# A change to a kernel

A Trainium2 kernel in raw Bass. Each change is traced through the code before it is run; then its result is given, and at the end why.

## The inputs

From the reference program:

~~~python
D_MODEL = 1024
BATCH = 1
SEQ = 256
DEPTH = 2
NORM_EPS = 1e-6
GLA_HEADS = 4
GLA_DV = D_MODEL // 8
GLA_DK = GLA_DV // 2
GLA_LOWRANK = 16
GLA_TAU = 16.0
GLA_CHUNK = 64
NSA_HEADS = 8
NSA_KV_GROUPS = 2
NSA_HEAD_DIM = D_MODEL // 16
CMP_BLOCK = 32
CMP_STRIDE = 16
CMP_HIDDEN = 4 * NSA_HEAD_DIM
SEL_BLOCK = 64
N_SELECT = 8
WINDOW = 512
Q_BLOCK = 128
D_INNER = 2 * D_MODEL
SSM_HEAD_DIM = 64
SSM_HEADS = D_INNER // SSM_HEAD_DIM
SSM_GROUPS = 4
SSM_STATE = 128
CONV_K = 4
SSM_CHUNK = 64
CONV_CH = D_INNER + 2 * SSM_GROUPS * SSM_STATE
FFN_DENSE = ((8 * D_MODEL // 3 + 127) // 128) * 128
N_EXPERTS = 8
TOP_K = 2
FFN_EXPERT = 7 * D_MODEL // 2
N_EVEN = (DEPTH + 1) // 2
N_ODD = DEPTH // 2
HYB_SPLITS = (GLA_HEADS * GLA_DK, GLA_HEADS * GLA_DK, GLA_HEADS * GLA_DV, GLA_LOWRANK, GLA_HEADS * GLA_DV,
              NSA_HEADS * NSA_HEAD_DIM, 6 * NSA_KV_GROUPS * NSA_HEAD_DIM, 3 * NSA_HEADS)
HYB_IN = sum(HYB_SPLITS)
SSM_SPLITS = (D_INNER, CONV_CH, SSM_HEADS)
def setup_inputs(seed=0):
    out = dict(first_inputs(seed))
    for name, value in second_inputs(seed + 1).items():
        if name != "x":
            out[name + "_2"] = value
    return out
def setup_inputs(seed=0):
    import zlib
    import numpy as np
    out = dict(_drawn_inputs(seed))
    spreads = {}
    factors = {'gla_gk_bias': 5.784,
     'gla_out_norm': 2.71,
     'nsa_cmp_pe': 5.432,
     'dense_mod_b': 3.024,
     'ssm_conv_b': 5.208,
     'ssm_d': 3.36,
     'moe_mod_b': 2.785,
     'norm1_g_2': 3.643,
     'ev_conv_b_2': 8.0,
     'ev_ln_g_2': 7.684,
     'ev_ln_b_2': 8.0,
     'ev_lq1_2': 6.696,
     'ev_lk1_2': 8.0,
     'ev_lq2_2': 8.0,
     'ev_lk2_2': 8.0,
     'ev_subln_g_2': 6.443,
     'od_hy_short_b_2': 8.0,
     'od_hy_b1_2': 8.0,
     'od_hy_freq1_2': 8.0,
     'od_hy_b2_2': 8.0,
     'od_hy_freq2_2': 8.0,
     'od_dn_alog_f_2': 8.0,
     'od_dn_dtb_f_2': 6.907,
     'od_dn_dtb_b_2': 3.666,
     'od_dn_norm_g_2': 8.0}
    for name, (base, spread) in spreads.items():
        noise = np.random.default_rng([zlib.crc32(name.encode()), seed]).standard_normal(out[name].shape)
        drawn = base * np.exp(spread * noise) if base else spread * noise
        out[name] = jnp.asarray(drawn.astype(out[name].dtype))
    for name, factor in factors.items():
        out[name] = (out[name] * factor).astype(out[name].dtype)
    return out
~~~

## The kernel

This version passes the check below. Parts that the changes do not touch are left out, as marked.

~~~python
from contextlib import ExitStack
import concourse.bass as bass
from concourse import mybir
import numpy as np
F32 = mybir.dt.float32
F32R = mybir.dt.float32r
U32 = mybir.dt.uint32
I32 = mybir.dt.int32
ALU = mybir.AluOpType
ACT = mybir.ActivationFunctionType
AX = mybir.AxisListType
MUL, ADD, SUB, MAX, MIN = ALU.mult, ALU.add, ALU.subtract, ALU.max, ALU.min
# ... lines 13 to 55 left out
        self.ap, self.name, self.before = ap, name, before
class Counts:
# ... lines 58 to 68 left out
    def take(self, *name, keep=False):
        while self.turn % 8 in self.kept.values():
            self.turn += 1
        i = self.turn % 8
        self.turn += 1
        b = Bank(self.banks[i], name, self.held_by[i])
        self.held_by[i] = name
        self.bank_of[name] = self.banks[i]
        if keep:
            self.kept[name] = i
        return b
    def drop(self, *name):
        self.kept.pop(name)
    def bank(self, *name):
        return self.bank_of[name]
# ... lines 84 to 91 left out
    def wait_ge(self, *name):
        if not self.c.counting:
            self._wait(*self.c.value[name])
        return self
    def wait_emptied(self, bank):
        if not self.c.counting and bank.before is not None:
            for one in self.c.emptied[bank.before]:
                self._wait(*one)
        return self
    def own(self):
        if self.mine is not None:
            self._wait(*self.mine)
        return self.g
    def done(self, *name, empties=None, frees=()):
        sem = name[0].split(".")[0] + "_" + WHO[self.who]
        self.n[sem] = self.n.get(sem, 0) + 1
        self.mine = (sem, self.n[sem])
        if self.c.counting:
            assert len(name) == 1 or name not in self.c.value, name
            assert self.c.signaller.setdefault(name[0], self.who) == self.who, name
            self.c.value[name] = self.mine
            if empties is not None:
                self.c.emptied.setdefault(empties, []).append(self.mine)
            for i in frees:
                self.c.freed.setdefault(i, []).append(self.mine)
        return self.c.sem(sem), 1
# ... lines 118 to 136 left out
def bc(ap, shape):
    return ap.broadcast_to(list(shape))
class Memory:
    def __init__(self, nc, ctx, n, size=ARENA, parts=()):
        self.at, self.size = 0, size
        self.ap = ctx.enter_context(nc.sbuf_tensor(f"AR{n}", [128, size], F32))
        self.fr = [ctx.enter_context(nc.sbuf_tensor(f"FR{n}_{i}", [128, k], F32R)) for i, k in enumerate(parts)]
# ... lines 144 to 153 left out
class Background:
    def __init__(self, step):
        self.left, self.step, self.j = list(MODS), step, 0
    def go(self, n=1):
        while n and self.left:
            n -= 1
            name, nt, _ = self.left[0]
            self.step(name, nt // 2, self.j)
            self.j += 1
            if self.j > nt // 2:
                self.left.pop(0)
                self.j = 0
    def finish(self, name):
        while any(m[0] == name for m in self.left):
            self.go()
# ... lines 169 to 201 left out
    bg = Background(step)
# ... lines 203 to 205 left out
        bg.go(2 if u in (6, 7) else 1)
# ... lines 207 to 276 left out
    def take(self, allowed, tag, key):
        place = min(allowed, key=lambda x: (self.key[x], x))
        before = self.holds.get(place)
        self.key[place], self.holds[place] = key, tag
        self.count[place] = self.count.get(place, 0) + 1
        return place, self.count[place], before
def program(nc, W, CS, SM, XIN, OUT):
    with ExitStack() as ctx:
        def sb(name, shape, dt=F32):
            return ctx.enter_context(nc.sbuf_tensor(name, shape, dt))
# ... lines 287 to 290 left out
        sml = sb("sml", [128, nsm])
        XT = sb("XT", [128, 8, 512])
        HT = sb("HT", [128, 8, 512])
# ... lines 294 to 296 left out
        RT = sb("RT", [128, 40])
# ... lines 298 to 300 left out
        counts = Counts(nc, ctx, banks)
        landed = [ctx.enter_context(nc.semaphore(f"s_landed{i}")) for i in range(RING + MORE)]
        landed2 = [ctx.enter_context(nc.semaphore(f"s_landed2_{i}")) for i in range(MORE)]
        s_in = {n: ctx.enter_context(nc.semaphore("s_in_" + n)) for n in ("c", "cst", "cst2", "sml", "x", "ctx")}
# ... lines 305 to 313 left out
        places, where = Places(), []
# ... lines 315 to 335 left out
        def cs(name, a=0, b=None, p=(0, 128)):
            o, k = co[name]
            return cst[p[0]:p[1], o + a:o + (k if b is None else b)]
# ... lines 339 to 341 left out
        def memory(n, *a):
            with ExitStack() as c:
                return Memory(nc, c, n, *a)
        ident, ones, eps, one = cs("ident"), cs("ones"), cs("eps"), cs("ones", 0, 1)
        def mm(g, out, pairs, first=True, final=True, loose=False):
            n = len(pairs)
            for i, (l, r) in enumerate(pairs):
                kw = {"start": first and i == 0, "stop": final and i == n - 1}
                if loose:
                    kw["skip_group_check"] = True
                ins = g.matmul(out, l, r, **kw)
            return ins
# ... lines 354 to 370 left out
        for name_, nt_, _ in MODS:
            first_mod[name_] = n_mods
            n_mods += nt_ // 2
        def mod_pe(g, s):
            bank = {}
            def step(name, slots, j):
                M = MN[name][0]
# ... lines 378 to 397 left out
        def mod_dve(g, s):
            def step(name, slots, j):
                M, N = MN[name]
# ... lines 401 to 434 left out
        def sums_pe(g, s, x, tiles, wait):
            b = counts.take(x + ".sums")
            s.wait_emptied(b)
            for k, row in enumerate(tiles):
                wait(k)
                for i, (t, q) in enumerate(row):
                    ins = mm(g, b.ap[:, t:t + 1], [(q, one)], first=k == 0 and i == 0, final=k == len(tiles) - 1 and i == len(row) - 1, loose=True)
            ins.then_inc(*s.done(x + ".sums"))
        def table_act(g, s):
            g.activation(RT[:, 0:1], eps, ACT.Sqrt).then_inc(*s.done("table"))
        def root_act(g, s, x, at, n, rows):
            s.wait_ge(x + ".sums")
            g.activation(RT[:, at:at + n], counts.bank(x + ".sums")[:, 0:n], ACT.Sqrt, bias=eps, scale=1.0 / rows).then_inc(
                *s.done(x + ".root", empties=(x + ".sums",)))
        def rstd_dve(g, s, x, at, n):
            s.wait_ge(x + ".root")
            g.reciprocal(RT[:, at:at + n], RT[:, at:at + n]).then_inc(*s.done(x + ".rstd"))
        def spread_pe(g, s, x, at, n):
            s.wait_ge(x + ".rstd")
            for t in range(n):
                if t % 4 == 0:
                    b = counts.take(x + ".wide", t // 4)
                    s.wait_emptied(b)
                ins = mm(g, b.ap[:, t % 4 * 128:t % 4 * 128 + 128], [(bc(RT[:, at + t:at + t + 1], (128, 128)), ident)])
                if t % 4 == 3 or t == n - 1:
                    ins.then_inc(*s.done(x + ".wide", t // 4))
        def norm_pe(g, s, x, halves=(0,)):
            for h in halves:
# ... lines 463 to 465 left out
                for k in range(8):
                    s.wait_ge("norm.sq", x, h, k)
                    ins = mm(g, b.ap[:, 0:256], [(ones, HT[:, k, c])], first=k == 0, final=k == 7)
                ins.then_inc(*s.done("norm.sum", x, h))
        def squares_act(g, s, x, ready=None, h=0):
            c = slice(h * 256, h * 256 + 256)
            for k in range(8):
                if ready is not None:
                    ready(h, k)
                g.activation(HT[:, k, c], XT[:, k, c], ACT.Square).then_inc(*s.done("norm.sq", x, h, k))
# ... lines 476 to 484 left out
        def shift_act(g, s, x, M, shift_at, hi=None, halves=(0,)):
            for h in halves:
                c = slice(h * 256, h * 256 + 256)
                for k in range(8):
                    s.wait_ge("norm.x", x, k, h)
                    g.activation((HT if hi is None else hi)[:, k, c], HT[:, k, c], ACT.Identity, bias=M[:, shift_at + k, h:h + 1]).then_inc(
                        *s.done("norm.h", x, k, h))
        def norm_dve(g, s, x, dst, weight, pair=None, M=None, shift_at=0, halves=(0,), between=None):
            for h in halves:
                c = slice(h * 256, h * 256 + 256)
                s.wait_ge("norm.root", x, h)
                g.reciprocal(RN[:, c], RN[:, c]).then_inc(*s.done("norm.rstd", x, h))
                if between is not None:
                    between()
                s.wait_ge("norm.rstd", x, h)
                for k in range(10):
                    if k < 8:
                        g.scalar_tensor_tensor(out=dst[:, k, c], in0=XT[:, k, c], scalar=weight(k, h), in1=RN[:, c], op0=MUL, op1=MUL).then_inc(
                            *s.done("norm.x", x, k, h))
                    if k >= 2 and pair is not None:
                        j = k - 2
                        s.wait_ge("norm.h", x, j, h)
                        g.scalar_tensor_tensor(out=pair[1][:, j, c], in0=HT[:, j, c], scalar=M[:, shift_at + j, h:h + 1], in1=pair[0][:, j, c].bitcast(F32),
                                               op0=ADD, op1=SUB).then_inc(*s.done("norm.lo", x, j, h))
        def mod_weight(name, i):
            return lambda k, h: MN[name][1][:, i, k, h:h + 1]
# ... lines 511 to 543 left out
        def down_pe(g, s, x, name, n, rhs, ready, bg=None, load=True, free=True, later=None, steps=None):
# ... lines 545 to 557 left out
        class Splits:
# ... lines 559 to 571 left out
            def make_act(self, g, s, n):
                while self.made < n:
# ... lines 574 to 578 left out
                    g.activation(self.pair(i)[0], src, ACT.Copy).then_inc(*s.done(self.x + ".hi", i))
# ... lines 580 to 624 left out
        hy = Stage()
        m_ = memory(1, 25900)
        hy.qd = m_.get(512, "p (k t) -> p k t", k=2)
        hy.kd = m_.get(512, "p (k t) -> p k t", k=2)
        hy.kte = m_.get(512, "p (k t) -> p k t", k=2)
        hy.vtm = m_.get(1024, "p (t c) -> p t c", t=2)
        hy.lr = m_.get(256)
        hy.gS = m_.get(256)
        hy.gt = m_.get(48, "p (t c) -> p t c", t=2)
        hy.rT = m_.get(1024, "p (k t) -> p k t", k=4)
        hy.qB = m_.get(1024, "p (k t) -> p k t", k=4)
        hy.K2 = m_.get(1024, "p (j g t) -> p j g t", j=2, g=2)
        hy.kS = [m_.get(256) for _ in range(2)]
        hy.vS = [m_.get(256, "p (t c) -> p t c", t=2) for _ in range(2)]
        hy.oA = m_.get(1024, "p (h t) -> p h t", h=4)
        hy.oB = m_.get(1024, "p (h t) -> p h t", h=4)
        hy.dec = m_.get(8, "p (k n) -> p k n", k=2)
        hy.ktm = m_.get(512, "p (t c) -> p t c", t=2)
        hy.AT = m_.get(1024, "p (x h c) -> p x h c", x=2, h=4)
        hy.SS = m_.get(768, "p (n k v) -> p n k v", n=3, k=2)
        hy.X = m_.get(1024, "p (j m c) -> p j m c", j=2, m=16)
        hy.cS = [m_.get(256) for _ in range(2)]
        hy.hT = m_.get(64, "p (k c) -> p k c", k=2)
        hy.hV = m_.get(256, "p (q k c) -> p q k c", q=2, k=2)
        hy.kc = m_.get(15)
        hy.vcz = m_.get(512, "p (h d) -> p h d", h=8)
        hy.sc = [[m_.get(1024 * (q + 1), "p (h k) -> p h k", h=8) for _ in range(2)] for q in range(2)]
        hy.scc = [m_.get(128, "p (h k) -> p h k", h=8) for _ in range(2)]
        hy.PTc = [m_.get(128) for _ in range(2)]
        hy.mx = [m_.get(24, "p (b h) -> p b h", b=3) for _ in range(2)]
        hy.su = [m_.get(24, "p (b h) -> p b h", b=3) for _ in range(2)]
        hy.PT = [m_.get(2048, "p (h x q) -> p h x q", h=8, x=2)]
        mark_ = m_.at
        hy.PT.append(m_.get(2048, "p (h x q) -> p h x q", h=8, x=2))
        m_.at = mark_
        hy.la = m_.get(512, "p (k t) -> p k t", k=2)
        hy.t1 = m_.get(512, "p (k t) -> p k t", k=2)
        hy.t2 = m_.get(512, "p (k t) -> p k t", k=2)
        hy.t3 = m_.get(512, "p (k t) -> p k t", k=2)
        hy.dist = cs("dist").rearrange("p (q k) -> p q k", q=2)
        hy.cmpb = cs("cmpb").rearrange("p (q h k) -> p q h k", q=2, h=8)
        hy.cmpm = cs("cmpm").rearrange("p (q k) -> p q k", q=2)
        hy.sq = hy.AT.rearrange("p x h c -> p (x h c)")
        hy.bend = hy.t2.rearrange("p k (n c) -> p (k n) c", c=64)[:, :, 63:64]
# ... lines 669 to 675 left out
        def hybrid_pe(g, s, bg):
# ... lines 677 to 709 left out
            def compressed(j):
# ... lines 711 to 714 left out
                for n in range(2):
                    wait_slot(s, two[n])
                    for m in range(8 * n, 8 * n + 8):
                        q = slice(32 * (m % 4), 32 * (m % 4) + 32)
                        ins = g.matmul(b.ap[q, 0:256], hy.X[:, j, m, :], by8(two[n])[:, m % 8, :], start=m < 4, stop=m >= 12, skip_group_check=True)
# ... lines 720 to 726 left out
            def probabilities(qt):
                for br in range(2):
                    s.wait_ge("hy.p", qt, br)
                    for h in range(8):
# ... lines 731 to 733 left out
                        for x in range(qt + 1):
                            ins = g.transpose(b.ap[:, (h % 2) * 256 + x * 128:(h % 2) * 256 + x * 128 + 128],
                                              hy.sc[qt][br][:, h, x * 128:x * 128 + 128], ident)
                        if h % 2:
                            ins.then_inc(*s.done("hy.pt_ps", qt, br, h // 2))
            def sparse_out(qt):
                b = counts.take("hy.ob", qt)
                s.wait_emptied(b).wait_ge("hy.ptc", qt).wait_ge("hy.vcz").wait_ge("hy.pt", qt, 1, 3)
                for hp in range(4):
# ... lines 743 to 748 left out
                    for i in range(n):
                        for o in range(2):
# ... lines 751 to 758 stand in the diff
            i, b = begin(HY_LOW)
            thin(g, b.ap[:, 0:256], by8(i), lambda k: HT[:, k, 0:256])
            thin(g, b.ap[:, 256:512], by8(i)[:, :, 32:64], lambda k: HT[:, k, 0:256]).then_inc(*s.done("hy.in", HY_LOW, frees=(i,)))
            rows(HY_CMP)
            bg.go()
            g.wait_ge(s_in["cst2"], 16)
            g.wait_ge(s_in["sml"], 16)
# ... lines 766 to 795 left out
            for x in range(2):
                for k in range(2):
                    ins = g.transpose(b.ap[:, (2 * x + k) * 128:(2 * x + k + 1) * 128], hy.kte[:, k, x * 128:x * 128 + 128], ident)
# ... lines 799 to 834 left out
            for h in range(4):
                s.wait_emptied(b[h])
                for x in range(2):
                    g.matmul(b[h].ap[:, x * 128:x * 128 + 128], hy.vtm[:, x, h * 128:h * 128 + 128], hy.AT[:, x, h, :], start=x == 0, stop=False,
                             skip_group_check=True)
# ... lines 840 to 858 left out
            sums_pe(g, s, "hy.rms", [[(t, hy.sq[:, t * 128:t * 128 + 128]) for t in range(8)]], lambda k: s.wait_ge("hy.sq"))
            probabilities(0)
            spread_pe(g, s, "hy.rms", 5, 8)
            for qt in range(2):
# ... lines 863 to 865 left out
                g.transpose(b.ap[:, 0:128], hy.scc[qt].rearrange("p h k -> p (h k)"), ident).then_inc(*s.done("hy.ptc_ps", qt))
# ... lines 867 to 877 left out
        def hybrid_act(g, s):
            def copy(dst, src, *name, **kw):
                g.activation(dst, src, ACT.Copy).then_inc(*s.done(*name, **kw))
# ... lines 881 to 910 left out
            s.own().activation(hy.t1, hy.t1, ACT.Ln, bias=one).then_inc(*s.done("hy.t1", 2))
            keys_values(HY_SLC)
            s.wait_ge("hy.cum", 1)
            g.activation(hy.t1, hy.t2, ACT.Exp, scale=1.0 / 16).then_inc(*s.done("hy.t1", 3))
            g.activation(hy.dec, hy.t2.rearrange("p k (n c) -> p k n c", c=64)[:, :, :, 63], ACT.Exp, scale=1.0 / 16).then_inc(*s.done("hy.dec"))
# ... lines 916 to 933 left out
            for q in range(2):
                g.activation(hy.hV[:, q, :, :].rearrange("p k (r c) -> p k r c", r=4),
                             bc(ps[1][:, :, q * 15:q * 15 + 16].unsqueeze(2), (128, 2, 4, 16)), ACT.Gelu_apprx_tanh).then_inc(
# ... lines 937 to 940 left out
            g.activation(hy.sq, hy.oA.rearrange("p h t -> p (h t)"), ACT.Square).then_inc(*s.done("hy.sq"))
# ... lines 942 to 945 left out
            table_act(g, s)
            root_act(g, s, "hy.rms", 5, 8, 128)
            def turned(qt):
                for br in range(2):
                    for n in range(4):
                        s.wait_ge("hy.pt_ps", qt, br, n)
                        if qt:
                            s.wait_ge("hy.ob_ps", 0)
                        copy(hy.PT[br][:, 2 * n:2 * n + 2, 0:qt + 1, :],
                             counts.bank("hy.pt", qt, br, n)[:, :].rearrange("p (h x q) -> p h x q", h=2, x=2)[:, :, 0:qt + 1, :],
                             "hy.pt", qt, br, n, empties=("hy.pt", qt, br, n))
            turned(0)
# ... lines 958 to 960 left out
            for qt in range(2):
                if qt:
                    turned(1)
                s.wait_ge("hy.ob_ps", qt)
                copy(hy.oB[:, :, qt * 128:qt * 128 + 128], counts.bank("hy.ob", qt)[:, :].rearrange("p (h q) -> p h q", h=4), "hy.oB", qt,
# ... lines 966 to 975 stand in the diff
                    *s.done("hy.qB", n, empties=("hy.in", HY_QB + n)))
            def scores(qt, br):
# ... lines 978 to 993 left out
            g.wait_ge(s_in["cst2"], 16)
# ... lines 995 to 998 left out
            for j in range(2):
                pe = sm("pe", j * 16, j * 16 + 16).unsqueeze(2)
                for q in range(2):
                    src = hy.K2[:, j, q, :].rearrange("p (c m i) -> p m c i", m=8, i=2)[:, :, :, 0]
                    s.wait_ge("hy.K2", j, q, 1)
                    for n in range(2):
                        g.tensor_tensor(hy.X[:, j, 8 * n:8 * n + 8, q * 15:q * 15 + 15], src[:, :, n:n + 15], bc(pe[:, 8 * n:8 * n + 8, :], (128, 8, 15)),
# ... lines 1006 to 1011 left out
            for k in range(2):
                g.tensor_tensor_scan(hy.t2[:, k, :], cs("scan"), hy.la[:, k, :], 0.0, MUL, ADD).then_inc(*s.done("hy.cum", k))
            s.own().tensor_tensor(hy.la.rearrange("p k (n c) -> p (k n) c", c=64), bc(hy.bend, (128, 8, 64)),
# ... lines 1015 to 1039 left out
            for n in range(3):
                s.wait_ge("hy.ss_ps", n).wait_ge("hy.dec")
# ... lines 1042 to 1053 left out
            g.tensor_tensor(hy.vcz, bc(ps[:, 128:192].unsqueeze(1), (128, 8, 64)), bc(cs("hm").unsqueeze(2), (128, 8, 64)), MUL).then_inc(
# ... lines 1055 to 1058 left out
            for qt in range(2):
# ... lines 1060 to 1065 left out
                s.own().tensor_tensor(c, c, bc(hy.mx[qt][:, 2, :].unsqueeze(2), (128, 8, 15)), ADD).then_inc(*s.done("hy.cs", qt))
            bg.go(2)
            def normalize(qt):
                KT, c = 128 * (qt + 1), hy.scc[qt][:, :, 0:15]
                s.wait_ge("hy.cx", qt)
                g.tensor_tensor(c, c, bc(hy.cmpm[:, qt, :].unsqueeze(1), (128, 8, 15)), MUL).then_inc(*s.done("hy.nm"))
# ... lines 1072 to 1081 left out
                for br in range(2):
                    g.tensor_tensor(hy.sc[qt][br], hy.sc[qt][br], bc(hy.su[qt][:, br, :].unsqueeze(2), (128, 8, KT)), MUL).then_inc(*s.done("hy.p", qt, br))
                g.tensor_tensor(c, c, bc(hy.su[qt][:, 2, :].unsqueeze(2), (128, 8, 15)), MUL).then_inc(*s.done("hy.pc", qt))
# ... lines 1085 to 1087 left out
            for i in range(2):
                o2 = hy.oA[:, 2 * i:2 * i + 2, :].rearrange("p h t -> p (h t)")
                s.wait_ge("hy.rms.wide", i)
                g.scalar_tensor_tensor(out=o2, in0=o2, scalar=sm("gla_norm"), in1=counts.bank("hy.rms.wide", i)[:, :], op0=MUL, op1=MUL).then_inc(
# ... lines 1092 to 1100 left out
        m_ = memory(2, 2600, (4 * SLOT, 4 * SLOT, 2048, 2048, 1536, 1536))
        de.fr, (de.HH, de.HL) = m_.fr[0:2], m_.fr[2:4]
# ... lines 1103 to 1152 left out
        def dense_act(g, s):
            g.dma_start(XT[:, :, 256:512], XIN[1].rearrange("(k p) t -> p k t", p=128)).then_inc(s_in["ctx"], 16)
# ... lines 1155 to 1159 left out
            for n in range(12):
                if n < 11:
# ... lines 1162 to 1171 left out
                    g.activation(de.d[0][:, n % 3, :, :], de.hid[n % 2], ACT.Copy).then_inc(*s.done("dn.d_hi", n))
# ... lines 1173 to 1175 left out
        def dense_dve(g, s, bg):
            bg.finish("dense_mod")
            s.wait_marks("hy.end")
            w = Splits("dn", de.names, de.fr, 4, from_ring)
            norm_dve(g, s, "dense", HT, mod_weight("dense_mod", 0), (by_k(de.HH), by_k(de.HL)), MN["dense_mod"][0], 0,
                     between=lambda: w.make_dve(g, s, 1))
# ... lines 1182 to 1198 left out
                    w.dve(g, s, 3)
                bg.go()
# ... lines 1201 to 1207 stand in the diff
        ma.xdt = m_.get(4096, "p (x h d) -> p x h d", x=2, h=32)
        ma.dt = m_.get(64, "p (t h) -> p t h", t=2)
        ma.t1 = m_.get(64, "p (t h) -> p t h", t=2)
        ma.q = m_.get(64, "p (t h) -> p t h", t=2)
        ma.z1 = m_.get(64, "p (t h) -> p t h", t=2)
        ma.av = m_.get(256, "p (t r h) -> p t r h", t=2, r=4)
        ma.ea = m_.get(32)
        ma.nc = m_.get(64, "p (t h) -> p t h", t=2)
        ma.dS = m_.get(256)
        ma.cum = m_.get(384)
        ma.cb = m_.get(4 * 384, "p (g c) -> p g c", g=4)
        ma.E = [m_.get(384) for _ in range(8)]
        ma.sq = m_.get(8 * 256, "p (k t) -> p k t", k=8)
        ma.y = ma.cv[:, 0:16, :]
# ... lines 1222 to 1226 left out
        def mamba_pe(g, s, bg):
# ... lines 1228 to 1236 left out
            def turned(n):
                s.wait_ge("ma.cs", 6 + 2 * n)
                for x in range(2):
                    b = counts.take("ma.x", x, n)
                    s.wait_emptied(b)
                    for k in range(4):
                        ins = g.transpose(b.ap[:, k * 128:k * 128 + 128], ma.cv[:, 4 * n + k, x * 128:x * 128 + 128], ident)
                    ins.then_inc(*s.done("ma.x_ps", x, n))
            def decays(i):
                b = [counts.take("ma.dec", 4 * i + q) for q in range(4)]
                for q in range(4):
                    s.wait_emptied(b[q])
                for q in range(4):
                    h, r = 4 * i + q, slice(32 * q, 32 * q + 32)
# ... lines 1251 to 1259 stand in the diff
                    s.wait_emptied(y).wait_ge("ma.w", 2 * k + 1)
                    for x in range(2):
                        for o in range(2):
                            h = 2 * k + o
                            ins = g.matmul(y.ap[64 * o:64 * o + 64, 128 * x:256], ma.xdt[:, x, h, :], ma.E[h % 8][:, 256 * x:256 + 128 * x],
                                           start=x == 0, stop=x == 1, skip_group_check=True)
                    ins.then_inc(*s.done("ma.y_ps", k))
            def sums(q):
                sums_pe(g, s, f"ma.rms{q}", [[(t, ma.sq[:, 4 * (q % 2) + k, t * 128:t * 128 + 128]) for t in range(2)] for k in range(4)],
                        lambda k: s.wait_ge("ma.sq", 4 * q + k))
            norm_pe(g, s, "ssm")
            bg.finish("ssm_mod")
            s.wait_marks("dn.end")
            norm_done(s, "ssm")
            i = slot("ssm_in", 0)
# ... lines 1275 to 1277 left out
            thin(g, b.ap[:, 0:256], by8(i), lambda k: HT[:, k, 0:256]).then_inc(*s.done("ma.dtS_ps", frees=(i,)))
# ... lines 1279 to 1286 left out
            b = counts.take("ma.cum")
# ... lines 1288 to 1290 left out
            mm(g, b.ap[:, 32:64], [(ones, av[0][:, 0:32]), (cs("tri"), av[1][:, 0:32])])
            mm(g, b.ap[:, 128:256], [(av[0], cs("tri"))])
# ... lines 1293 to 1301 stand in the diff
                        s.wait_emptied(b)
                        mm(g, b.ap[:, 0:256], [(ma.cv[:, 16 + q, 0:128], ma.cv[:, 20 + q, :])])
# ... lines 1304 to 1312 stand in the diff
                if i:
                    outputs(i - 1)
                if i >= 3 and i % 2:
                    sums((i - 3) // 2)
            spread_pe(g, s, "ma.rms0", 7, 2)
            acc = down_begin("ma.down")
            for i in range(8):
                if i == 1:
                    sums(3)
                if i in (1, 2):
                    spread_pe(g, s, f"ma.rms{i}", 7 + 2 * i, 2)
# ... lines 1324 to 1330 stand in the diff
            norm_act(g, s, "ssm", lambda h, k: s.wait_ge("res", "dn.down", k))
            shift_act(g, s, "ssm", MN["ssm_mod"][0], 0)
            s.wait_marks("dn.end")
            def silu(n):
# ... lines 1335 to 1340 stand in the diff
                ps = counts.bank("ma.in", n)
                s.wait_ge("ma.in", n)
# ... lines 1343 to 1345 left out
                g.activation(ma.raw[:, raw_tile(n):raw_tile(n) + 2, 3:259], pair2(ps), ACT.Copy).then_inc(*s.done("ma.pr", n))
# ... lines 1347 to 1356 left out
                if n == 6:
                    s.wait_ge("ma.cum_ps")
                    g.activation(ma.cum[:, 0:256], counts.bank("ma.cum")[:, 128:384], ACT.Copy).then_inc(*s.done("ma.cum0"))
                    g.activation(ma.cum[:, 256:384], counts.bank("ma.cum")[:, 256:384], ACT.Copy).then_inc(*s.done("ma.cum"))
# ... lines 1361 to 1366 left out
                    silu(n - 2)
            def square(k):
                q = k // 4
                s.wait_ge("ma.yz", k)
                if q >= 2:
                    s.wait_ge(f"ma.rms{q - 2}.sums")
                g.activation(ma.sq[:, k % 8, :], ma.y[:, k, :], ACT.Square).then_inc(*s.done("ma.sq", k))
            for h in range(32):
                e, ps = ma.E[h % 8], counts.bank("ma.dec", h)
                s.wait_ge("ma.dec", h).wait_ge("ma.nc")
                if h >= 8:
                    s.wait_ge("ma.y_ps", (h - 8) // 2)
                g.activation(e[:, 0:256], ps[:, 0:256], ACT.Exp, bias=ma.nc[:, 0, h:h + 1]).then_inc(*s.done("ma.ex0", h))
# ... lines 1380 to 1388 stand in the diff
                root_act(g, s, f"ma.rms{q}", 7 + 2 * q, 2, 512)
            s.mark("ma.end")
        def mamba_dve(g, s, bg):
            bg.finish("ssm_mod")
            norm_dve(g, s, "ssm", HT, mod_weight("ssm_mod", 0))
            s.wait_marks("dn.end")
            g.memset(ma.raw[:, :, 0:3], 0.0).then_inc(*s.done("ma.pad"))
            for n in range(1, 21):
                if n == 2:
                    s.wait_ge("ma.dt_ps")
                    g.tensor_tensor(ma.dt, counts.bank("ma.dt")[:, 0:64].rearrange("p (t h) -> p t h", t=2), bc(sm("dt_bias").unsqueeze(1), (128, 2, 32)),
                                    ADD).then_inc(*s.done("ma.dt", empties=("ma.dt",)))
                if n == 4:
                    softplus(g, s, ("ma.sp", 1), ma.dt, ma.t1, ma.z1, ma.q)
                    s.wait_ge("ma.ea")
                    s.own()
                    for x in range(2):
# ... lines 1406 to 1412 stand in the diff
                    for q in range(4):
                        s.wait_ge("ma.cb_ps", q)
                        g.tensor_copy(ma.cb[:, q, :], counts.bank("ma.cb", q)[:, 0:384]).then_inc(*s.done("ma.cb", q, empties=("ma.cb", q)))
                bg.go(ssm_steps(n))
                if n <= 12:
                    k = conv_tiles(n)[0]
                    s.wait_ge("ma.pr", n).wait_ge("ma.pad")
                    for j in range(3):
                        for m in (k, k + 1):
# ... lines 1422 to 1429 stand in the diff
                                        bc(ma.dt[:, x, 8 * i:8 * i + 8].unsqueeze(2), (128, 8, 64)), MUL).then_inc(
                            *s.done("ma.xdt", x, i, empties=("ma.x", x, i)))
            def gated(q):
                rstd_dve(g, s, f"ma.rms{q}", 7 + 2 * q, 2)
                s.wait_ge(f"ma.rms{q}.wide", 0)
                R = counts.bank(f"ma.rms{q}.wide", 0)[:, 0:256]
                for k in range(4 * q, 4 * q + 4):
                    g.scalar_tensor_tensor(out=ma.y[:, k, :], in0=ma.y[:, k, :], scalar=sm("gate_norm", k, k + 1), in1=R, op0=MUL,
                                           op1=MUL).then_inc(*s.done("ma.g", k, empties=(f"ma.rms{q}.wide", 0) if k % 4 == 3 else None))
            def output(k):
                s.wait_ge("ma.y_ps", k)
                g.scalar_tensor_tensor(out=ma.cv[:, k, :], in0=ma.cv[:, k, :], scalar=sm("ssm_d", k, k + 1), in1=counts.bank("ma.y", k)[:, 0:256],
                                       op0=MUL, op1=ADD).then_inc(*s.done("ma.y", k, empties=("ma.y", k)))
                s.wait_ge("ma.pr", 13 + k // 2)
                s.own().tensor_tensor(ma.y[:, k, :], ma.y[:, k, :], ma.z[:, k, :], MUL).then_inc(*s.done("ma.yz", k))
            for h in range(32):
                e = ma.E[h % 8]
                s.wait_ge("ma.ex", h)
                g.tensor_tensor(e, e, ma.cb[:, h // 8, :], MUL).then_inc(*s.done("ma.w", h))
                if h >= 5 and h % 2:
                    output((h - 5) // 2)
            for k in (14, 15):
                output(k)
            for q in range(4):
                gated(q)
            for i in range(8):
# ... lines 1456 to 1459 left out
        m_ = memory(4, 25900)
# ... lines 1461 to 1479 left out
        spare_ = HT[:, :, :].rearrange("p k t -> p (k t)")
# ... lines 1481 to 1490 left out
        def weight(p, name, n):
            j = m_at[name, n]
            if p == "mo":
                return flat(m_first + j), (landed[where[m_first + j][0]], 16 * where[m_first + j][1]), m_first + j
# ... lines 1495 to 1520 left out
        def route_act(g, s):
# ... lines 1522 to 1524 left out
            for x in range(2):
                for n in range(2):
                    s.wait_ge("mo.htm_ps", x, n)
                    g.activation(mo.htm[:, x, n * 512:n * 512 + 512], counts.bank("mo.htm", x, n)[:, :], ACT.Copy).then_inc(
# ... lines 1529 to 1564 left out
        def experts_pe(g, s, p):
# ... lines 1566 to 1580 left out
            def up(b):
                sums = [sum_of(4 * b + i) for i in range(4)]
# ... lines 1583 to 1651 left out
        def experts_act(g, s, p):
            def prep(e):
# ... lines 1654 to 1656 left out
                g.activation(mo.ST[e % 2], counts.bank(p + ".sgt", e)[:, 0:256], ACT.Copy).then_inc(*s.done(p + ".st", e, empties=(p + ".sgt", e)))
                for n in range(2):
# ... lines 1659 to 1661 left out
                    g.activation(mo.hg[e % 2][:, 4 * n:4 * n + 4, :], counts.bank(p + ".gather", e, n)[:, 0:4 * CAP].rearrange("p (k j) -> p k j", k=4),
                                 ACT.Copy).then_inc(*s.done(p + ".g", e, n, empties=(p + ".gather", e, n)))
# ... lines 1664 to 1778 left out
        m_ = memory(5)
        ev.R = m_.get(512)
# ... lines 1781 to 1794 left out
        ev.sq = ev.U[:, 0:2048]
# ... lines 1796 to 2115 left out
        m_ = memory(7, 25900)
# ... lines 2117 to 2124 left out
        od.cs = m_.get(128, "p (d i c) -> p d i c", d=2, i=4)
# ... lines 2126 to 2189 left out
        def odd_pe(g, s, bg):
# ... lines 2191 to 2386 left out
            def outputs(i):
                for h in range(4):
                    for d in range(2):
# ... lines 2390 to 2393 left out
                        ins = mm(g, counts.bank("od.o", d, i)[:, h * 64:h * 64 + 64], [(od.v[d][i % 2][q, h * 128:h * 128 + 128], od.at[d][q, x, h, :])],
                                 first=False, loose=True)
# ... lines 2396 to 2399 left out
            for i in range(8):
# ... lines 2401 to 2404 left out
                for h in range(4):
                    for d, x, n in now:
                        q = slice(64 * n, 64 * n + 64)
                        ins = mm(g, b[d].ap[q, h * 128:h * 128 + 128], [(od.XIb[d][q, x, h, :], od.vtm[q, x, h * 128:h * 128 + 128])],
                                 first=h == 0, final=i == 0, loose=True)
                        if i == 0 and h == 3:
                            ins.then_inc(*s.done("od.ws_ps", d, i))
                for h in range(4 if i else 0):
                    for d, x, n in now:
# ... lines 2414 to 2416 left out
                        ins = mm(g, b[d].ap[q, h * 128:h * 128 + 128], [(od.WT[d][:, x // 2, n, x % 2, h, :], od.S[d][i % 2][:, h, :])],
                                 first=False, loose=True)
# ... lines 2419 to 2436 left out
                for d, x, n in now:
                    if x < 2:
# ... lines 2439 to 2441 left out
                        for h in range(4):
                            ins = mm(g, b.ap[:, h * 64:h * 64 + 64], [(od.S[d][i % 2][:, h, :], od.qd[d][:, h, c0:c0 + 64])], first=h == 0, final=False,
                                     loose=True)
# ... lines 2445 to 2616 left out
        def odd_dve(g, s, bg):
# ... lines 2618 to 2735 left out
            for i in range(2):
                v = qf[:, i * 512:i * 512 + 512]
                s.wait_ge("od.lq.wide", i)
                g.scalar_tensor_tensor(out=v, in0=v, scalar=128.0 ** -0.5, in1=counts.bank("od.lq.wide", i)[:, :], op0=MUL, op1=MUL).then_inc(
# ... lines 2740 to 2762 left out
            s.own().scalar_tensor_tensor(out=od.g, in0=od.g, scalar=-1.0, in1=bc(od.ea.unsqueeze(1), (128, 4, 8)), op0=MUL, op1=MUL).then_inc(*s.done("od.g"))
# ... lines 2764 to 2775 left out
            for i in range(4):
                v = kf[:, i * 512:i * 512 + 512]
                s.wait_ge("od.lk.wide", i)
                g.tensor_tensor(v, v, counts.bank("od.lk.wide", i)[:, :], MUL).then_inc(*s.done("od.kn", i, empties=("od.lk.wide", i)))
# ... lines 2780 to 2805 left out
            for d, u in od.late:
# ... lines 2807 to 2810 left out
                g.tensor_tensor(eights(od.XIw[d][:, 2 * u:2 * u + 2, :, :]), v, bc(od.bb[:, d, 8 * u:8 * u + 8].unsqueeze(2), (128, 8, 64)), MUL).then_inc(
# ... lines 2812 to 2842 left out
            for i in range(2):
                s.wait_ge("od.rms.wide", i)
                v = od.of[:, i * 512:i * 512 + 512]
                g.scalar_tensor_tensor(out=v, in0=v, scalar=sm("dn_norm"), in1=counts.bank("od.rms.wide", i)[:, :], op0=MUL, op1=MUL).then_inc(
# ... lines 2847 to 2850 left out
        def odd_pool(g, s):
            for lvl in range(6):
                for d in range(2):
# ... lines 2854 to 2862 left out
                    g.tensor_tensor(eights(od.Cm[d][lvl % 2]), eights(od.L[d]), bc(lv.unsqueeze(1), (128, 16, 64)), MUL).then_inc(*s.done("od.cm", d, lvl))
            for d, u in od.late:
                s.wait_ge("od.xi", 5, d, u).wait_ge("od.dxi_ps", 5, d, 1)
                x = slice(2 * u, 2 * u + 2)
                g.tensor_tensor(od.XIb[d][:, x, :, :], od.XI[d][:, x, :, :], bc(od.beta[:, x, 4 * d:4 * d + 4].unsqueeze(3), (128, 2, 4, 64)), MUL).then_inc(
                    *s.done("od.xib", d, u))
            for i in range(1, 7):
                for d in range(2):
# ... lines 2871 to 2874 left out
                    g.tensor_tensor(od.S[d][(i + 1) % 2], od.S[d][i % 2], bc(od.ecol[:, d, n, 4 * x:4 * x + 4].unsqueeze(2), (128, 4, 128)), MUL).then_inc(
# ... lines 2876 to 2920 left out
        def scalar(g, s):
            g.dma_start(C1[:, :], SM[:, 0:8]).then_inc(s_in["c"], 16)
            g.dma_start(cst[:, 0:EARLY], CS[:, 0:EARLY]).then_inc(s_in["cst"], 16)
            g.dma_start(XT[:, :, 0:256], XIN[0].rearrange("(k p) t -> p k t", p=128)).then_inc(s_in["x"], 16)
            g.dma_start(sml[:, :], SM).then_inc(s_in["sml"], 16)
            g.dma_start(cst[:, EARLY:ncst], CS[:, EARLY:ncst]).then_inc(s_in["cst2"], 16)
            g.wait_ge(s_in["c"], 16)
            g.activation(SC[:, 0:8], C1[:, :], ACT.Silu).then_inc(*s.done("silu", "first"))
            g.wait_ge(s_in["cst"], 16)
            g.wait_ge(s_in["x"], 16)
            norm_act(g, s, "hy")
            g.wait_ge(s_in["sml"], 16)
# ... lines 2933 to 2950 left out
        counts.counting = False
# ... lines 2952 to 2969 left out
def constants():
# ... lines 2971 to 2974 left out
    c["ident"] = np.eye(128)
# ... lines 2976 to 2979 left out
    pos = np.where(half[:, None] == 0, t[None, :] // 64, t[None, :] % 64)
    ang = pos * inv[p % 16][:, None]
    c["cos"] = np.cos(ang)
    c["sin"] = np.sin(ang) * np.where((p % 32) < 16, -1.0, 1.0)[:, None]
    q = p[:, None, None] + 128 * np.arange(2)[None, :, None]
    c["dist"] = np.where(t <= q, -(q - t).astype(np.float64), -1e30)
# ... lines 2986 to 2989 left out
    c["cmpb"] = np.where(ok[:, :, None, :], -sl[None, None, :, None] * (q - cen)[:, :, None, :], -1e30)
# ... lines 2991 to 2998 left out
    c["iota"] = np.broadcast_to(np.where(np.arange(128) < CAP, np.arange(128), np.arange(128) - 32), (128, 128))
# ... lines 3000 to 3015 left out
        w = 1 << k
        lv.append((s // (2 * w) == r // (2 * w)) & (r % (2 * w) >= w) & (s % (2 * w) < w))
# ... lines 3018 to 3024 stand in the diff
    f64 = np.float64
    t = np.arange(256, dtype=f64)[:, None]
    fr = np.arange(256, dtype=f64)[None, :]
    th = 2 * np.pi * ((t * fr) % 512) / 512
# ... lines 3029 to 3044 left out
    dec = np.exp(-(tl * delta).astype(f64))
    return np.stack([np.concatenate([tile(D), tile(B)], 1), np.concatenate([tile(I), tile(dec)], 1)]).astype(f)
def small(x):
# ... lines 3048 to 3055 left out
    def wide(a):
# ... lines 3057 to 3059 left out
    d = {
# ... lines 3061 to 3066 left out
        "conv_b": vec(g["ssm_conv_b"]), "dt_bias": wide(g["ssm_dt_bias"]), "a_log": wide(g["ssm_a_log"]),
# ... lines 3068 to 3087 left out
    return np.ascontiguousarray(np.concatenate([d[n] for n, _ in SMALL], 1), dtype=f)
# ... lines 3089 to 3145 left out
~~~

## The check

Each version is built for the chip and then run in the instruction-level simulator with its race detector on. The run must end, and the outputs must be finite and agree with the reference within bounds. A version can fail by a data race, a semaphore race, a deadlock, NaN or inf, wrong values, a read of memory that it has not written, or a refusal by the build. The simulator fills memory that was never written with NaN and refuses most reads of bytes that still belong to an earlier tile.

## Change 1, to the kernel above

~~~diff
--- before.py
+++ after.py
@@ -751,8 +751,7 @@
                             ins = g.matmul(b.ap[half(o), hp * 128:hp * 128 + 128], *pairs[o][i], start=i == 0, stop=i == n - 1, skip_group_check=True)
                 ins.then_inc(*s.done("hy.ob_ps", qt))
             g.wait_ge(s_in["cst"], 16)
-            for _ in range(8):
-                bg.go()
+            bg.go(5)
             norm_pe(g, s, "hy")
             bg.finish("hyb_mod")
             norm_done(s, "hy")
@@ -966,10 +965,13 @@
                      empties=("hy.ob", qt))
             s.mark("hy.end")
         def hybrid_dve(g, s, bg):
-            g.wait_ge(s_in["sml"], 16)
-            bg.finish("hyb_mod")
-            s.own()
-            norm_dve(g, s, "hy", HT, mod_weight("hyb_mod", 0))
+            def last_of_modulation():
+                bg.go(2)
+                g.wait_ge(s_in["sml"], 16)
+                bg.finish("hyb_mod")
+                s.own()
+            bg.go(6)
+            norm_dve(g, s, "hy", HT, mod_weight("hyb_mod", 0), between=last_of_modulation)
             def queries(n):
                 s.wait_ge("hy.in", HY_QB + n)
                 g.tensor_scalar(hy.qB[:, 2 * n:2 * n + 2, :], pair2(counts.bank("hy.in", HY_QB + n)), 0.125, None, MUL).then_inc(
@@ -1201,7 +1203,8 @@
             residual_dve(g, s, "dn.down", ("dn.used", len(de.names) - 1), MN["dense_mod"][0], 16)
             s.mark("dn.end")
         ma = Stage()
-        m_ = memory(3, 25900)
+        m_ = memory(3, 25500, (384,))
+        ma.fr = m_.fr[0]
         ma.z = m_.get(4096, "p (k t) -> p k t", k=16)
         ma.cv = m_.get(6144, "p (k t) -> p k t", k=24)
         ma.raw = m_.get(8 * 259, "p (k t) -> p k t", k=8)
@@ -1251,9 +1254,9 @@
                     g.matmul(b[q].ap[:, 0:384], bc(cs("ident", 32 * q + h, 32 * q + h + 1, (32 * q, 32 * q + 32)), (32, 128)), ma.cum[r, :],
                              start=True, stop=False, skip_group_check=True)
                 for q in range(4):
-                    for c in (0, 256):
-                        ins = g.matmul(b[q].ap[:, c:c + 128], ident, cs("future"), start=False, stop=True, skip_group_check=True)
-                    ins.then_inc(*s.done("ma.dec", 4 * i + q))
+                    g.matmul(b[q].ap[:, 0:384].rearrange("p (c t) -> p c t", c=3)[:, 0:3:2, :], ma.fr[:, 0:128],
+                             ma.fr[:, 128:384].rearrange("p (c t) -> p c t", c=2), start=False, stop=True, skip_group_check=True).then_inc(
+                        *s.done("ma.dec", 4 * i + q))
             def outputs(i):
                 for k in (2 * i, 2 * i + 1):
                     y = counts.take("ma.y", k)
@@ -1293,9 +1296,9 @@
             mm(g, b.ap[:, 256:384], [(av[0], ones), (av[1], cs("tri"))]).then_inc(*s.done("ma.cum_ps"))
             for n in range(5, 13):
                 project(n)
-                if n >= 8 and n % 2 == 0:
-                    turned((n - 8) // 2)
-                if n == 6:
+                if n >= 9 and n % 2:
+                    turned((n - 9) // 2)
+                if n == 8:
                     for q in range(4):
                         s.wait_ge("ma.cs", 4)
                         b = counts.take("ma.cb", q)
@@ -1304,9 +1307,9 @@
                         mm(g, b.ap[:, 256:384], [(ma.cv[:, 16 + q, 128:256], ma.cv[:, 20 + q, 128:256])]).then_inc(*s.done("ma.cb_ps", q))
             for n in range(13, 21):
                 project(n)
-                if n == 14:
-                    turned(3)
-            s.wait_ge("ma.cum")
+                if n in (13, 15):
+                    turned((n - 9) // 2)
+            s.wait_ge("ma.cum").wait_ge("ma.future")
             for i in range(9):
                 if i < 8:
                     decays(i)
@@ -1324,7 +1327,7 @@
                 if i == 2:
                     spread_pe(g, s, "ma.rms3", 13, 2)
                 down_slot(g, s, "ma.down", "ssm_out", i, 8, acc, lambda k: ma.y[:, k, :], [("ma.g", 2 * i + 1)])
-                bg.go((0, 0, 0, 1, 1, 1, 2, 3)[i])
+                bg.go((1, 0, 1, 1, 1, 1, 1, 2)[i])
             down_end("ma.down")
             s.mark("ma.end")
         def mamba_act(g, s):
@@ -1335,6 +1338,9 @@
                 k = conv_tiles(n)[0]
                 s.wait_ge("ma.cv", k + 1, 2)
                 g.activation(ma.cv[:, k:k + 2, :], ma.cv[:, k:k + 2, :], ACT.Silu).then_inc(*s.done("ma.cs", n))
+            g.activation(ma.fr[:, 0:128], ident, ACT.Copy).then_inc(*s.done("ma.ident"))
+            for c in (128, 256):
+                g.activation(ma.fr[:, c:c + 128], cs("future"), ACT.Copy).then_inc(*(s.done("ma.future") if c == 256 else s.done("ma.future0")))
             s.wait_ge("ma.dtS_ps")
             g.activation(ma.dS, counts.bank("ma.dtS")[:, 0:256], ACT.Copy).then_inc(*s.done("ma.dtS", empties=("ma.dtS",)))
             for n in range(1, 13):
@@ -1380,9 +1386,8 @@
                 g.activation(e[:, 256:384], ps[:, 256:384], ACT.Exp, bias=ma.nc[:, 1, h:h + 1]).then_inc(*s.done("ma.ex", h, empties=("ma.dec", h)))
                 if h >= 9 and h % 2:
                     square((h - 9) // 2)
-                if h in (17, 25):
-                    q = h // 8 - 2
-                    root_act(g, s, f"ma.rms{q}", 7 + 2 * q, 2, 512)
+            for q in (0, 1):
+                root_act(g, s, f"ma.rms{q}", 7 + 2 * q, 2, 512)
             for k in range(12, 16):
                 square(k)
             for q in (2, 3):
@@ -1406,7 +1411,7 @@
                         g.scalar_tensor_tensor(out=ma.av[:, x, :, :], in0=bc(ma.dt[:, x:x + 1, :], (128, 4, 32)), scalar=-1.0,
                                                in1=bc(ma.ea.unsqueeze(1), (128, 4, 32)), op0=MUL, op1=MUL).then_inc(
                             *(s.done("ma.av") if x else s.done("ma.av0")))
-                if n == 7:
+                if n == 9:
                     s.wait_ge("ma.cum_ps").wait_ge("ma.cum")
                     g.tensor_scalar(ma.nc, counts.bank("ma.cum")[:, 0:64].rearrange("p (t h) -> p t h", t=2), -1.0, None, MUL).then_inc(
                         *s.done("ma.nc", empties=("ma.cum",)))
@@ -1422,8 +1427,8 @@
                             s.wait_ge(*(("ma.cv", m, j - 1) if j else ("ma.tap", m)))
                             g.scalar_tensor_tensor(out=ma.cv[:, m, :], in0=ma.raw[:, raw_tile(n) + m - k, j:j + 256], scalar=sm("conv_w", 24 * j + m, 24 * j + m + 1),
                                                    in1=ma.cv[:, m, :], op0=MUL, op1=ADD).then_inc(*s.done("ma.cv", m, j))
-                if n >= 9 and n % 2 and n <= 15:
-                    i = (n - 9) // 2
+                if n >= 10 and n % 2 == 0 and n <= 16:
+                    i = (n - 10) // 2
                     for x in range(2):
                         s.wait_ge("ma.x_ps", x, i)
                         g.tensor_tensor(ma.xdt[:, x, 8 * i:8 * i + 8, :], counts.bank("ma.x", x, i)[:, :].rearrange("p (h d) -> p h d", h=8),
@@ -3018,7 +3023,7 @@
     c["lvb"] = np.concatenate(lv, 1)
     c["idc"], c["upf"], c["upb"] = s == r, s <= r, s >= r
     c["sel"] = p[:, None] % 32 == p[None, 0:32]
-    c["future"] = np.where(p[None, :] < p[:, None], -1e30, 0.0)
+    c["future"] = np.where(p[None, :] < p[:, None], -2.0 ** 100, 0.0)
     c["hm"] = p[:, None] // 16 == np.arange(8)[None, :]
     return np.ascontiguousarray(np.concatenate([c[n].reshape(128, k).astype(f) for n, k in CONST], 1))
 def dft():
~~~

### Trace

1. Hunks in order.
   - Hybrid PE: `for _ in range(8): bg.go()` becomes `bg.go(5)`.
   - Hybrid DVE: the `sml` wait, `bg.finish` and `s.own()` move into `between`, after `bg.go(6)` and the norm reciprocal.
   - Memory 3: arena 25500 words plus an F32R part `ma.fr` of 384.
   - `decays`: two fp32 mask matmuls per bank become one F32R matmul with a strided output.
   - Mamba PE: `turned` moves to n = 9, 11, 13, 15, the `ma.cb` block moves from n = 6 to n = 8, and a `ma.future` wait is added.
   - Down loop: the `bg.go` tuple changes.
   - ACT: three copies fill `ma.fr`.
   - ACT: `root_act` for q = 0, 1 leaves the h loop and runs after it.
   - DVE: `ma.nc` and the cb copies move from n = 7 to n = 9, and `xdt` moves to n = 10, 12, 14, 16.
   - Constant: `future` becomes -2^100.

2. Hybrid start. Can DVE stall PE here? PE issues 5 steps, then `norm_pe`, which waits for `norm.sq` from ACT, then finishes the modulation. DVE does 6 steps and then waits for `norm.root`. A sixth DVE step could need a PE step behind `norm_pe`, but that norm waits on ACT squares, not on the DVE reciprocal. No cycle is visible. `between` runs `bg.finish("hyb_mod")` and `s.own()` before `weight(k, h)` is read, and `norm.rstd` is still waited for. Whether one of the first eight DVE steps reads `sml` lies in the omitted lines of `mod_dve`.

3. Space. The printed `ma` pieces are z 4096, cv 6144, raw 2072, xdt 4096, four of 64 (256), av 256, ea 32, nc 64, dS 256, cum 384, cb 1536, E 3072 and sq 2048. That is 24312 words, within 25500. Arena plus part is 25884 words, below the old 25900. The omitted lines after `ma.y` may take more; 1188 words are free.

4. `ma.fr`: who writes it, and when? ACT writes columns 0:128, 128:256 and 256:384 after `s.wait_marks("dn.end")`, so earlier owners of those bytes are finished. `cs("future")` may lie in the late constants. `hybrid_dve` waits for `cst2`, and DVE later reaches `s.mark("dn.end")`, which ACT waits for. PE waits for `ma.future`, the last of the three ACT increments. ScalarE is strict FIFO by the Trainium skill's PSUM page, so that count covers the others.

5. Mask matmul. The output `[:, 0:3:2, :]` addresses columns 0:128 and 256:384, 256 fp32 in one bank. The moving operand is [128, 2, 128] and the stationary is [128, 128]. Both operands are F32R, and 1, 0 and -2^100 are powers of two or zero, so rounding loses nothing. `start=False` follows the `start=True` matmul over 0:384 in the same bank, so it adds. Columns 128:256 stay unmasked, as with the old c = 0 and 256. This closes.

6. Projection order. Does moving cb to n = 8 lock a bank? Let `ma.cum` be take P. Projections 5 to 8 are P+1..P+4, and cb0..cb3 are P+5..P+8, so with the kept `ada0` bank skipped cb2 reuses the bank of `ma.cum`. It is emptied by `ma.nc` on DVE at n = 9, ahead of the cb copies in that block. To reach n = 9, DVE needs `ma.pr` 8, hence project(8), which PE issues before cb. This closes, unless a background take between shifts the numbers, and then the same order still serves.

7. `turned`. Takes go on: in9 at P+9, x(0,0) and x(1,0) at P+10 and P+11, in10 at P+12 reusing cb0 and in11 at P+13 reusing cb1 (both emptied at DVE n = 9). x(.,1) is at P+14 and P+15, in12 at P+16, in13 at P+17, and x(.,2) is at P+18 and P+19, where P+18 reuses x(1,0), emptied by `xdt` at DVE n = 10. That needs only `ma.x_ps` 0 and `ma.pr` 10, both already fed. x(.,3) is at P+22 and P+23, where P+22 reuses x(1,1), emptied at DVE n = 12. All producers are earlier in PE order.

8. The moved `root_act`. It is the call that signals `empties=(x + ".sums",)`, so it alone gives back the bank of `ma.rms0.sums`. `sums_pe` does `b = counts.take(x + ".sums")` without `keep`. Does PE reuse that bank before the h loop ends?
   - In PE's loop over i, `decays(i)` takes 4 banks, `outputs(i - 1)` takes 2 (`ma.y` for k = 2(i-1) and 2(i-1)+1), and an odd i from 3 on adds `sums`.
   - At i = 3: decays(3), outputs(2), then sums(0) at take S.
   - At i = 4: four decays at S+1..S+4, and two y banks at S+5 and S+6. No sums.
   - At i = 5: decays(5) takes S+7..S+10. S+7, for q = 0 and h = 20, is the same bank, the kept `ada0` bank being skipped. Kept banks are skipped by advancing `turn`, so they cannot push the return beyond one trip around.

9. Follow that take. `decays` runs `s.wait_emptied(b[q])` for all four before any matmul, so PE stops at i = 5 until `ma.rms0.root` is signalled. None of `ma.dec` 20..23 has been issued. ACT's loop does `s.wait_ge("ma.dec", h)` for h = 0..31, so it stops at h = 20. The new `for q in (0, 1): root_act(...)` stands after that loop at the outer indentation, and ScalarE's queue is strict FIFO. PE waits for ACT's root, and ACT waits for PE's `ma.dec` 20.

10. Did the old place avoid this? The root for q = 0 ran at h = 17, before ACT needed h = 20, and it needed sums(0) from PE at i = 3, fed by `square(0..3)` at h = 9..15. So the bank was free when decays(5) asked. sums(1), taken at i = 5, was likewise released at h = 25, before the decays of i = 7 (h = 28). The move removes both.

11. Remaining places. The down tuple sums to 8 as before; its DVE counterpart is in omitted lines. It lies beyond the stop at i = 5 in any case.

12. Weighing: the memory, mask and projection changes close on the printed lines. The cycle of step 9 follows from fixed bank rotation and two in-order queues, so it holds on every schedule. The forecast is a deadlock in the state-space decays at i = 5.

Verdict before the run: it deadlocks (chance of passing: 3 in 100).

### Result

The version deadlocked.

~~~text
DeadlockException: Deadlock detected!
simulate(): machine quiescent with 64 timeline(s) still parked — deadlock:
  core 0 I-30806: parked on SemWait { wait: SyncWait { sync_type: semaphore, id: 162, ant_name: Some("s_ma_act"), wait_mode: sem_ge_imm, wait_value: Some(113), wait_reg: None }, receive_overhead_ns: 7 }
  core 0 I-336: parked on SemWait { wait: SyncWait { sync_type: semaphore, id: 133, ant_name: Some("s_down_pe"), wait_mode: sem_ge_imm, wait_value: Some(5), wait_reg: None }, receive_overhead_ns: 0 }
  core 0 I-36136: parked on SemWait { wait: SyncWait { sync_type: semaphore, id: 135, ant_name: Some("s_ma_pe"), wait_mode: sem_ge_imm, wait_value: Some(65), wait_reg: None }, receive_overhead_ns: 8 }
[cut]
~~~

## Trying a fix

Step 9 found this cycle: `s_ma_act` at 113 is likely PE awaiting `ma.rms0.root`, `s_ma_pe` at 65 ACT awaiting `ma.dec` 20; the message is cut. A repair must empty the sums banks inside the loop; copying them to `RT` there leaves both Sqrts after it.

~~~diff
--- before.py
+++ after.py
@@ -1387,6 +1387,13 @@
                 if h >= 9 and h % 2:
                     square((h - 9) // 2)
+                if h in (17, 25):
+                    q = h // 8 - 2
+                    s.wait_ge(f"ma.rms{q}.sums")
+                    g.activation(RT[:, 7 + 2 * q:9 + 2 * q], counts.bank(f"ma.rms{q}.sums")[:, 0:2], ACT.Copy).then_inc(
+                        *s.done(f"ma.rms{q}.held", empties=(f"ma.rms{q}.sums",)))
             for q in (0, 1):
-                root_act(g, s, f"ma.rms{q}", 7 + 2 * q, 2, 512)
+                s.wait_ge(f"ma.rms{q}.held")
+                g.activation(RT[:, 7 + 2 * q:9 + 2 * q], RT[:, 7 + 2 * q:9 + 2 * q], ACT.Sqrt, bias=eps, scale=1.0 / 512).then_inc(
+                    *s.done(f"ma.rms{q}.root"))
             for k in range(12, 16):
                 square(k)
~~~

The copies at h = 17 and 25 empty the two banks before decays 20 and 28 are needed, as the old roots did. The columns of `RT` are the old ones, and each Sqrt waits for its copy. The remaining risk is the down loop, which the deadlock hid: `bg.go` at i = 0 may take a bank that `spread_pe` for `ma.rms3` needs before DVE, still in `gated(3)`, empties it. That rests on left-out lines. Chance of passing: 66 in 100.

The patched version passed the check.

The run confirms the cure; PE still waits, now for the copies at h = 17 and 25, and ACT runs two extra copies. It was not run on a chip. The reading of 113 as PE's wait for `ma.rms0.root` is false (PE does wait for that root, at a higher count): printed increments alone put that root at 115 or later; 113 is likely DVE at `ma.ex` 20. "must empty" is too strong: taking the two sums banks with `keep=True`, and dropping them later, would also keep the decays off them (not run). The forecast's `bg.go` risk guessed at left-out lines.

## Why change 1 failed

The deciding rule is in the code: a bank taken again waits for its emptier, and ACT's queue runs in order. Before the change the roots at h = 17 and h = 25 stood ahead of the `ma.dec` waits at h = 20 and h = 28, which protected these lines. A chip would hang too (not run): the semaphore waits are in the program, and the Trainium skill's PSUM page gives ScalarE a strict FIFO queue.

The trace in hindsight. The forecast was right. Steps 8 and 9 decided it: the same-bank reuse at S+7 and the stop at h = 20. Step 10's account of the old releases at h = 17 and h = 25 holds, and the patched version releases the banks at the same two points.

Step 2 left to omitted lines whether an early DVE modulation step reads `sml`; the failing run got past the hybrid part into the mamba loop with no race reported. Steps 6 and 7 likewise: projections, cb and `turned` ran through without a bank cycle. Step 3's free 1188 words rested on unseen pieces, but the build went through. The failing run stopped short of testing the mask's values and the later down loop; the patched version ran both and passed, with no hunk tested alone.

To carry over. When the instruction that frees a rotating PSUM bank is moved later on its queue, count the takes until that bank comes round, and check that the freeing instruction does not stand behind a wait that is fed only after the next take of that bank.
